# A change to a kernel

A Trainium2 kernel in Tile for eight cores. Each change is traced through the code before it is run; then its result is given, and at the end why.

## The inputs

From the reference program:

~~~python
D_MODEL = 1024
BATCH = 1
SEQ = 2048
DEPTH = 1
HEAD_DIM = 64
D_DIFF = D_MODEL // 2
D_DIL = D_MODEL - D_DIFF
DIFF_V_DIM = 2 * HEAD_DIM
N_HEADS_DIFF = D_DIFF // DIFF_V_DIM
N_HEADS_DIL = D_DIL // HEAD_DIM
D_MIX = D_DIFF + D_DIL
D_IN = 3 * D_DIFF + 3 * D_DIL
DIL_PATTERNS = ((128, 1), (512, 4), (2048, 16))
DIL_BLOCK = 64
Q_BLOCK = 128
D_FF = 4 * D_MODEL
D_PLE = 256
ROPE_THETA = 10000.0
NORM_EPS = 1e-6
SUBLN_EPS = 1e-5
NEG_INF = -1e30
kernel_name = "hybrid_diffattn_dilated_encoder_layer"
_drawn_inputs = setup_float32
def setup_float32(seed: int = 0) -> dict:
    key = jax.random.key(0)
    ks = jax.random.split(key, 20)
    f32 = jnp.float32
    nrm = lambda k, shape, s: jax.random.normal(k, shape, f32) * s
    gain = lambda k, shape: 1.0 + 0.05 * jax.random.normal(k, shape, f32)
    return {
        "x": jax.random.normal(ks[0], (BATCH, SEQ, D_MODEL), f32),
        "p": jax.random.normal(ks[1], (DEPTH, BATCH, SEQ, D_PLE), f32),
        "w_in": nrm(ks[2], (DEPTH, D_MODEL, D_IN), D_MODEL ** -0.5),
        "w_out": nrm(ks[3], (DEPTH, D_MIX, D_MODEL), D_MIX ** -0.5),
        "g_mix": gain(ks[4], (DEPTH, D_MODEL)),
        "lambda_q1": nrm(ks[5], (DEPTH, HEAD_DIM), 0.1),
        "lambda_k1": nrm(ks[6], (DEPTH, HEAD_DIM), 0.1),
        "lambda_q2": nrm(ks[7], (DEPTH, HEAD_DIM), 0.1),
        "lambda_k2": nrm(ks[8], (DEPTH, HEAD_DIM), 0.1),
        "g_subln": gain(ks[9], (DEPTH, DIFF_V_DIM)),
        "g_mlp": gain(ks[10], (DEPTH, D_MODEL)),
        "w_up": nrm(ks[11], (DEPTH, D_MODEL, D_FF), D_MODEL ** -0.5),
        "w_down": nrm(ks[12], (DEPTH, D_FF, D_MODEL), 0.5 * D_FF ** -0.5),
        "g_ple": gain(ks[13], (DEPTH, D_MODEL)),
        "w_ple_gate": nrm(ks[14], (DEPTH, D_MODEL, D_MODEL), D_MODEL ** -0.5),
        "w_ple_proj": nrm(ks[15], (DEPTH, D_PLE, D_MODEL), D_PLE ** -0.5),
        "g_final": gain(ks[16], (D_MODEL,)),
    }
def setup_float32(seed=0):
    import zlib
    import numpy as np
    out = dict(_drawn_inputs(seed))
    spreads = {}
    factors = {'lambda_q1': 8.0, 'lambda_k2': 3.149, 'g_ple': 7.338}
    for name, (base, spread) in spreads.items():
        noise = np.random.default_rng([zlib.crc32(name.encode()), seed]).standard_normal(out[name].shape)
        drawn = base * np.exp(spread * noise) if base else spread * noise
        out[name] = __import__('jax').numpy.asarray(drawn.astype(out[name].dtype))
    for name, factor in factors.items():
        out[name] = (out[name] * factor).astype(out[name].dtype)
    return out
def setup_inputs():
    return {k: jnp.asarray(v).astype(jnp.bfloat16) for k, v in setup_float32(0).items()}
~~~

## The kernel

This version passes the check below. Parts that the changes do not touch are left out, as marked.

~~~python
import math
import numpy as np
import ml_dtypes
import concourse.bass as bass
import concourse.tile as tile
from concourse import mybir
from concourse.replica_groups import get_cc_xor_peer_info
BF = mybir.dt.bfloat16
F = mybir.dt.float32
ACT = mybir.ActivationFunctionType
ALU = mybir.AluOpType
AX = mybir.AxisListType
RG = [list(range(8))]
S = 2048
D = 1024
def input_shard_spec():
    return {
        "x": (None, ("core_a", "core_b", "hbm"), None),
        "p": (None, None, ("core_a", "core_b", "hbm"), None),
    }
def _tables():
    bf = ml_dtypes.bfloat16
# ... lines 23 to 27 left out
    big = np.float32(3.3e38)
# ... lines 29 to 43 left out
def kernel(tc, ins, outs):
# ... lines 45 to 52 left out
    KB = 1024
    from contextlib import ExitStack
    with ExitStack() as st:
        ov = st.enter_context(tc.sbuf_pool(name="ov", bufs=1))
        sb = st.enter_context(tc.sbuf_pool(name="sb", bufs=1))
        wk = st.enter_context(tc.sbuf_pool(name="wk", bufs=2))
        sm = st.enter_context(tc.sbuf_pool(name="sm", bufs=4))
        pb = st.enter_context(tc.psum_pool(name="pb", bufs=4))
        po = st.enter_context(tc.psum_pool(name="po", bufs=4))
        dr = st.enter_context(tc.tile_pool(name="dr", bufs=1, space=bass.MemoryType.DRAM))
        def after(inst, prev):
            tc.add_manual_dep(
                inst.ins, prev.ins.name,
                mybir.DependencyInfo(mybir.DependencyClass.NoSync, mybir.DependencyReason.DATA), reason="order")
        loads = []
        def wload(out, in_):
            i = nc.sync.dma_start(out=out, in_=in_)
            loads.append(i)
            if len(loads) > 2:
                tc.add_manual_dep(
                    i.ins, loads[-3].ins.name,
                    mybir.DependencyInfo(mybir.DependencyClass.Sync, mybir.DependencyReason.DATA),
                    reason="bounded prefetch",
                )
            return i
        xin = sb.tile([128, 2, D], BF, name="xin")
        for c in range(2):
            nc.sync.dma_start(out=xin[:, c, :], in_=ins["x"][0, 128 * c:128 * c + 128, :])
        misc = sb.tile([128, 1280], BF, name="misc")
        nc.scalar.dma_start(out=misc[:, 0:128], in_=misc_d[:, 0:128])
        ident, m16, ma = misc[:, 0:128], misc[:, 128:256], misc[:, 256:1280]
        growa = ov.tile([8, 128], BF, name="growa", offset=121 * KB)
        grow = ov.tile([32, 128], BF, name="grow", offset=122 * KB)
        nc.vector.memset(grow[:], 0.0)
        nc.scalar.dma_start(out=growa[:], in_=ins["g_mix"][0, :].rearrange("(k p) -> k p", p=128))
        cs = ov.tile([128, 2, 256], BF, name="cs", offset=123 * KB)
# ... lines 89 to 91 left out
        for i, (n, c0) in enumerate(order):
            t = ov.tile([128, 8, 512], BF, name=f"win_{n}", offset=8 * KB * i)
# ... lines 94 to 99 left out
        lamv = ov.tile([128, 4, 64], BF, name="lamv", offset=117 * KB)
        for i, n in enumerate(["lambda_q1", "lambda_q2", "lambda_k1", "lambda_k2"]):
            nc.sync.dma_start(out=lamv[:, i, :], in_=ins[n][0, :].partition_broadcast(128))
        gfin = sb.tile([128, D], BF, name="gfin")
        nc.sync.dma_start(out=gfin[:], in_=ins["g_final"][:].partition_broadcast(128))
        prow = ov.tile([128, 2, 256], BF, name="prow", offset=116 * KB)
        nc.sync.dma_start(out=prow[:], in_=ins["p"][0, 0].rearrange("(c p) e -> p c e", c=2))
        RX, RO, R4 = 128 * KB, 136 * KB, 64 * KB
        o = RO
        def at(shape, name, dt=BF, **kw):
            nonlocal o
            t = ov.tile(shape, dt, name=name, offset=o, **kw)
            n = 2 if dt == BF else 4
            for d in shape[1:]:
                n *= d
            o += (n + 31) // 32 * 32 * kw.get("bufs", 1)
            return t
# ... lines 117 to 126 left out
        rVd = at([128, 16, 66], "rVd")
        Kd = at([66, 2560], "Kd")
        Qd = at([66, 2048], "Qd")
# ... lines 130 to 134 left out
        rK = at([66, 8, 2, 256], "rK")
        rQ = at([66, 8, 2, 2, 64], "rQ")
        rV = at([128, 8, 2, 130], "rV")
        o_pt = max(o, 116 * KB)
        assert o_pt + 12 * KB <= RX, o
        zt = ov.tile([128, 2, 64], BF, name="zt", offset=120 * KB)
        nc.vector.memset(zt[:], 0.0)
        vpad = dr.tile([2560, 64], BF, name="vpad")
# ... lines 143 to 148 left out
        w_ple = ov.tile([128, 2, D], BF, name="w_ple_s", offset=RX + 4 * KB)
        wload(w_ple[:], ins["w_ple_proj"][0].rearrange("(k p) n -> p k n", p=128))
        wtab = ov.tile([128, 3968], BF, name="wtab", offset=0)
        wload(wtab[:], win_d[:, :])
        nc.vector.memset(sV[:, :, :, 128:130], 1.0)
        def late_consts(after):
            def ms(ap, v):
                i = nc.gpsimd.memset(ap, v)
                tc.add_manual_dep(
                    i.ins, after.ins.name,
                    mybir.DependencyInfo(mybir.DependencyClass.Sync, mybir.DependencyReason.DATA), reason="norm first")
# ... lines 160 to 168 left out
        gcol = sb.tile([128, 32], F, name="gcol")
        gsub = sb.tile([128, 1], F, name="gsub")
        neglam = sb.tile([128, 1], F, name="neglam")
        def gains(src, lo, n):
            gps = po.tile([128, 32], BF, name="one")
            nc.tensor.transpose(gps[:, 0:n], src[0:n, :], ident[0:n, 0:n])
            nc.vector.tensor_copy(gcol[:, lo:lo + n], gps[:, 0:n])
        def late_gains():
            gains(grow, 8, 24)
            nc.vector.tensor_scalar(gsub[:], gcol[:, 24:25], 1.0 - (0.8 - 0.6), None, op0=ALU.mult)
            lamp = ov.tile([128, 2, 64], F, name="lamp", offset=118 * KB)
            nc.vector.tensor_tensor(lamp[:], lamv[:, 0:2, :], lamv[:, 2:4, :], op=ALU.mult)
            lams = sb.tile([128, 2], F, name="lams")
            nc.vector.tensor_reduce(lams[:], lamp[:], axis=AX.X, op=ALU.add)
            lame = sb.tile([128, 2], F, name="lame")
            nc.scalar.activation(lame[:], lams[:], ACT.Exp)
            lam_init = 0.8 - 0.6 * math.exp(0.0)
            nc.vector.scalar_tensor_tensor(neglam[:], lame[:, 1:2], -lam_init, lame[:, 0:1], op0=ALU.add, op1=ALU.subtract)
        warm = ov.tile([128, 512], BF, name="warm", offset=114 * KB + 512)
        nc.vector.memset(warm[:], 0.0)
        wps = po.tile([128, 512], F, name="one")
# ... lines 190 to 192 left out
        mhalf = sb.tile([128, 4], F, name="mhalf")
        nc.vector.memset(mhalf[:], -0.5)
        def rsqrt(out, in_, eps, n):
            t = sm.tile([128, n], F, name=f"rs_in{n}")
            nc.gpsimd.tensor_scalar(t[:], in_, eps, None, op0=ALU.add)
            nc.gpsimd.tensor_tensor(out, t[:], mhalf[:, 0:n], op=ALU.pow)
        xT = ov.tile([128, 8, 256], BF, name="xT", offset=RX)
        rx = sb.tile([128, 2], F, name="rx")
        for c in range(2):
            for n in range(2):
                tp = po.tile([128, 4, 128], BF, name="one")
# ... lines 204 to 208 left out
        ssx = sm.tile([128, 2], F, name="ssx")
        for c in range(2):
            junk = ov.tile([128, D], BF, name="junk_in", offset=124 * KB)
            nc.scalar.activation(junk[:], xin[:, c, :], ACT.Square, scale=1.0 / math.sqrt(D), accum_out=ssx[:, c:c + 1])
        rsqrt(rx[:], ssx[:], 1e-6, 2)
        rhi = sm.tile([128, 2], BF, name="rhi")
        nc.vector.tensor_copy(rhi[:], rx[:])
        rlo = sm.tile([128, 2], BF, name="rlo")
        nc.vector.tensor_tensor(rlo[:], rx[:], rhi[:], op=ALU.subtract)
        rbc = po.tile([128, 2, 128], F, name="one")
# ... lines 219 to 221 left out
        cs2 = sb.tile([128, 2, 256], BF, name="cs2")
# ... lines 223 to 226 left out
        ones2 = sb.tile([128, 2], BF, name="ones2")
# ... lines 228 to 231 left out
        def rope_block(wt):
            i = ropen[0] % 2
            ropen[0] += 1
            raw = ov.tile([128, 4, 256], BF, name=f"raw{ropen[0]}", offset=(48 + 8 * i) * KB)
            sw = ov.tile([128, 4, 256], BF, name=f"sw{ropen[0]}", offset=(50 + 8 * i) * KB)
            m1 = ov.tile([128, 4, 256], BF, name=f"m1{ropen[0]}", offset=(52 + 8 * i) * KB)
            m2 = ov.tile([128, 4, 256], BF, name=f"m2{ropen[0]}", offset=(54 + 8 * i) * KB)
            for hh in range(2):
                e = slice(2 * hh, 2 * hh + 2)
                ps = pb.tile([128, 2, 256], F, name="big")
# ... lines 242 to 245 left out
                sq = ov.tile([128, 2, 256], BF, name="sq", offset=126 * KB, bufs=2)
# ... lines 247 to 254 left out
        def a2a(dst, src, pattern):
            with tc.collective(replica_groups=RG, shared_outs=[dst], sems=1) as cc:
                (recv,) = cc.sems
                inc = cc.remote_dma_broadcast_einops(dst, src, remote_sem=recv, rearrange=pattern)
                cc.wait_inc(recv, inc, acquire=[dst])
        PAT = "R p S f -> S p R f"
# ... lines 261 to 267 left out
        def norm_cols(sq, i):
            for b in range(2):
                for c in range(2):
                    nc.tensor.matmul(nps[0][:, c, 2 * (2 * i + b):2 * (2 * i + b) + 2], sq[:, b, 128 * c:128 * c + 128], ones2[:],
                                     start=True, stop=True)
        def norm_flags():
            nm = sm.tile([128, 2], F, name="nm")
            nc.vector.tensor_reduce(nm[:], nps[0][:], axis=AX.X, op=ALU.max)
            nc.vector.tensor_tensor(nm[:], nm[:], rx[:], op=ALU.mult)
            nmb = sm.tile([128, 2], F, name="nmb")
            nc.vector.tensor_tensor(nmb[:], nm[:], rx[:], op=ALU.mult)
            nc.vector.tensor_copy(sVd[:, :, :, 64], nmb[:].unsqueeze(1).broadcast_to([128, 8, 2]))
            nc.vector.tensor_copy(sVd[:, :, :, 65], nmb[:].unsqueeze(1).broadcast_to([128, 8, 2]))
        def v_block(wt, evac):
            for c in range(2):
                ps = po.tile([128, 512], F, name="one")
                for k in range(8):
                    nc.tensor.matmul(ps[:], xT[:, k, 128 * c:128 * c + 128], wt[:, k, :], start=(k == 0), stop=(k == 7))
                evac(c, ps)
        with tc.collective(replica_groups=RG, shared_outs=[dK, dQ, dKg, dQg, dV, dVg], sems=6) as cc:
            incs = {}
            def send(i, dst, src):
                incs[i] = cc.remote_dma_broadcast_einops(dst, src, remote_sem=cc.sems[i], rearrange=PAT)
            def wait(i, dst):
                cc.wait_inc(cc.sems[i], incs[i], acquire=[dst])
            nps[0] = po.tile([128, 2, 32], F, name="one")
            m1, m2 = rope_block(win["kd"])
            sK5 = sK[:].rearrange("p (h u) m r -> p h u m r", u=2)
            for m in range(2):
                q = slice(64 * m, 64 * m + 64)
                nc.vector.tensor_tensor(sK5[:, :, 0, m, :], m1[q], m2[q], op=ALU.add)
            nc.vector.tensor_copy(sK5[:, :, 1, :, :], sK5[:, :, 0, :, :])
            send(0, dK, sK[:].rearrange("p s m r -> p s (m r)"))
            late_consts(raws[0])
            m1, m2 = rope_block(win["qd"])
            for m in range(2):
                q = slice(64 * m, 64 * m + 64)
                for c in range(2):
                    v1 = m1[q, :, 128 * c:128 * c + 128].rearrange("p h (u i) -> p h u i", u=2)
                    v2 = m2[q, :, 128 * c:128 * c + 128].rearrange("p h (u i) -> p h u i", u=2)
                    ov_ = sQ[:, :, m, c, :].rearrange("p (h u) i -> p h u i", u=2)
                    nc.vector.tensor_tensor(ov_, v1, v2, op=ALU.add)
            send(1, dQ, sQ[:].rearrange("p s m c i -> p s (m c i)"))
            for i, n, dst, rdst in ((2, "kg", sDk, dKg), (3, "qg", sDq, dQg)):
                m1, m2 = rope_block(win[n])
                d4 = dst[:].rearrange("p (b u) r -> p b u r", u=2)
                for u in range(2):
                    q = slice(64 * u, 64 * u + 64)
                    nc.vector.tensor_tensor(d4[:, :, u, :], m1[q], m2[q], op=ALU.add)
                send(i, rdst, dst[:])
            norm_flags()
            wait(0, dK)
            wait(1, dQ)
            vdl = []
            v_block(win["vg"], lambda c, ps: nc.scalar.activation(
                sVd[:, :, c, 0:64], ps[:].rearrange("p (h d) -> p h d", h=8), ACT.Copy, scale=rx[:, c:c + 1]))
            send(5, dVg, sVd[:].rearrange("p s c d -> p s (c d)"))
            v_block(win["vd"], lambda c, ps: vdl.append(nc.scalar.activation(
                sV[:, :, c, 0:128].rearrange("p (h u) d -> p h u d", u=2),
                ps[:].rearrange("p (h d) -> p h d", h=4).unsqueeze(2).broadcast_to([128, 4, 2, 128]), ACT.Copy, scale=rx[:, c:c + 1])))
            send(4, dV, sV[:].rearrange("p s c d -> p s (c d)"))
            wait(2, dKg)
            wait(3, dQg)
            wait(5, dVg)
            wait(4, dV)
        nc.gpsimd.dma_start(out=vpad[256:2304, :].rearrange("(t p) d -> p t d", p=128), in_=rVd[:, :, 0:64])
        nc.gpsimd.dma_start(out=V16[:, :, 0:64], in_=vpad[256:2304, :].rearrange("(p r) d -> p r d", r=16))
        for r in range(4):
            nc.gpsimd.dma_start(out=V4[:, :, r, 0:64], in_=vpad[:, :].rearrange("(j p r) d -> p j r d", p=128, r=4)[:, :, r, :])
        nc.gpsimd.dma_start(out=V1[:, :, 0:64], in_=vpad[192:192 + 17 * 128, :].rearrange("(j p) d -> p j d", p=128))
        late_gains()
        pT = sb.tile([128, 2, 256], BF, name="pT")
        tp = po.tile([128, 2, 256], BF, name="one")
        for c in range(2):
            for k in range(2):
                nc.tensor.transpose(tp[:, k, 128 * c:128 * c + 128], prow[:, c, 128 * k:128 * k + 128], ident)
        nc.scalar.copy(pT[:], tp[:])
        def ple_proj(c):
            ple[c] = sb.tile([128, D], BF, name=f"ple{c}")
            for n in range(2):
                ps = pb.tile([128, 512], F, name="big")
                for k in range(2):
                    nc.tensor.matmul(ps[:], pT[:, k, 128 * c:128 * c + 128], w_ple[:, k, 512 * n:512 * n + 512], start=(k == 0), stop=(k == 1))
                nc.scalar.copy(ple[c][:, 512 * n:512 * n + 512], ps[:])
        ple = [None, None]
        ple_proj(0)
        ple_proj(1)
        w_gate = sb.tile([128, 8, D], BF, name="w_gate_s")
        for hh in range(2):
            i_ = wload(w_gate[:, 4 * hh:4 * hh + 4, :], ins["w_ple_gate"][0, 512 * hh:512 * hh + 512, :].rearrange("(k p) n -> p k n", p=128))
            if hh == 0:
                tc.add_manual_dep(
                    i_.ins, vdl[-1].ins.name,
                    mybir.DependencyInfo(mybir.DependencyClass.Sync, mybir.DependencyReason.DATA), reason="exchange first")
        w_out = ov.tile([128, 8, D], BF, name="w_out_s", offset=RO)
        for hh in range(2):
            wload(w_out[:, 4 * hh:4 * hh + 4, :], ins["w_out"][0, 512 * hh:512 * hh + 512, :].rearrange("(k p) n -> p k n", p=128))
        w_up = []
        for i in range(8):
            t = ov.tile([128, 8, 512], BF, name=f"w_up{i}", offset=8 * KB * i)
            w_up.append(t)
            wload(t[:], ins["w_up"][0, :, 512 * i:512 * i + 512].rearrange("(k p) n -> p k n", p=128))
        LIM = 480.0
        fm = sm.tile([128, 1], BF, name="fm")
        nc.vector.tensor_reduce(fm[:], rVd[:, :, 64], axis=AX.X, op=ALU.max)
        fT = po.tile([1, 128], BF, name="one")
        nc.tensor.transpose(fT[:], fm[:], ident)
        f1 = sm.tile([1, 1], F, name="f1")
        nc.vector.tensor_reduce(f1[:], fT[:], axis=AX.X, op=ALU.max)
        fi = sm.tile([1, 1], mybir.dt.int32, name="fi")
        nc.vector.tensor_scalar(fi[:], f1[:], LIM, None, op0=ALU.is_gt)
        ET = mybir.EngineType
        unsafe = nc.values_load(fi[0:1, 0:1], engines=[ET.PE, ET.DVE], min_val=0, max_val=1)
        with tc.If(unsafe > 0):
            tmp = ov.tile([128, 512], F, name="wtmp", offset=o_pt + 8 * KB)
            qc = ov.tile([64, 128], BF, name="qc", offset=o_pt + 10 * KB)
            mx = ov.tile([128, 32, 4], F, name="mx", offset=o_pt + 10 * KB + 256)
            for m in range(2):
                for c in range(2):
                    for qt in range(4):
                        nc.vector.tensor_copy(qc[:].rearrange("p (s i) -> p s i", s=2), rQ[0:64, 2 * qt:2 * qt + 2, m, c, :])
                        for g in range(4):
                            ps = pb.tile([128, 512], F, name="big")
                            nc.tensor.matmul(ps[:].rearrange("p (a r) -> p a r", a=2), qc[:], rK[0:64, 2 * g:2 * g + 2, m, :], start=True, stop=True)
                            nc.vector.tensor_reduce(mx[:, 8 * m + 4 * c + qt, g:g + 1], ps[:], axis=AX.X, op=ALU.max)
            for qt in range(16):
                for g in range(4):
                    ps = pb.tile([128, 512], F, name="big")
                    nc.tensor.matmul(ps[:], Qd[0:64, 128 * qt:128 * qt + 128], Kd[0:64, 256 + 512 * g:768 + 512 * g], start=True, stop=True)
                    w0 = 1920 - 128 * qt + 512 * g
                    nc.vector.tensor_tensor(tmp[:], ps[:], wtab[:, w0:w0 + 512], op=ALU.min)
                    nc.vector.tensor_reduce(mx[:, 16 + qt, g:g + 1], tmp[:], axis=AX.X, op=ALU.max)
            m1_ = ov.tile([128, 32], F, name="m1_", offset=o_pt + 10 * KB + 768)
            nc.vector.tensor_reduce(m1_[:], mx[:], axis=AX.X, op=ALU.max)
            mhl = ov.tile([128, 2, 32], BF, name="mhl", offset=o_pt + 10 * KB + 896)
            nc.vector.tensor_scalar(mhl[:, 0, :], m1_[:], -1.0, None, op0=ALU.mult)
            nc.vector.scalar_tensor_tensor(mhl[:, 1, :], m1_[:], -1.0, mhl[:, 0, :], op0=ALU.mult, op1=ALU.subtract)
            z = ov.tile([128, 66], BF, name="z", offset=o_pt + 11 * KB)
            nc.vector.memset(z[:], 0.0)
            for i in range(32):
                nc.vector.tensor_copy(z[:, 64:66], mhl[:, :, i])
                row = po.tile([66, 128], F, name="one")
                nc.tensor.matmul(row[:], z[:], ident, start=True, stop=True)
                if i < 16:
                    m, c, qt = i // 8, i // 4 % 2, i % 4
                    nc.vector.tensor_copy(rQ[64:66, 2 * qt:2 * qt + 2, m, c, :], row[64:66, :].rearrange("p (s i) -> p s i", s=2))
                else:
                    nc.vector.tensor_copy(Qd[64:66, 128 * (i - 16):128 * (i - 16) + 128], row[64:66, :])
        rO = []
        last_so = [None]
        pending = []
        mix_in = []
        def diff_attn(c, hook=None):
            accs = [po.tile([128, 3, 129], F, name="one") for _ in range(3)]
            for a in accs:
                nc.vector.memset(a[:], 0.0)
            def acc(i):
                return accs[i // 3][:, i % 3, :]
            for t in range(16):
                if hook is not None:
                    hook(t)
                r, j = t // 2, t % 2
                pts = []
                for m in range(2):
                    sp = pb.tile([128, 512], F, name="big")
                    mm = nc.tensor.matmul(
                        sp[:].rearrange("p (s i) -> p s i", s=8),
                        rK[:, r, m, 128 * j:128 * j + 128], rQ[:, :, m, c, :], start=True, stop=True)
                    if m == 0 and pending:
                        after(mm, pending.pop(0))
                    pt = ov.tile([128, 512], BF, name="pt", offset=o_pt, bufs=8)
                    nc.scalar.activation(pt[:], sp[:], ACT.Exp, scale=0.125)
                    pts.append(pt)
                for qt in range(4):
                    for m in range(2):
                        nc.tensor.matmul(
                            acc(2 * qt + m), pts[m][:, 128 * qt:128 * qt + 128], rV[:, r, j, 0:129],
                            start=False, stop=(t == 15), skip_group_check=True)
            aS = ov.tile([128, 9, 129], F, name=f"aS{c}", offset=RX if c == 0 else 99 * KB)
            for b in range(3):
                n = 3 if b < 2 else 2
                if b == 1:
                    e_ = nc.vector.tensor_copy(aS[:, 3 * b:3 * b + n, :], accs[b][:, 0:n, :])
                else:
                    nc.scalar.copy(aS[:, 3 * b:3 * b + n, :], accs[b][:, 0:n, :])
            if mix_in:
                after(e_, mix_in[-1])
            return aS
        def diff_norm(c, aS):
            rl = sm.tile([128, 9], F, name="rl")
            nc.vector.reciprocal(rl[:, 0:8].unsqueeze(2), aS[:, 0:8, 128:129])
            rl2 = sm.tile([128, 4], F, name="rl2")
            nc.vector.tensor_scalar(rl2[:], rl[:, 0:8].rearrange("p (q m) -> p q m", m=2)[:, :, 1], neglam[:], None, op0=ALU.mult)
            od = ov.tile([128, 4, 128], F, name="od", offset=o_pt + 8 * KB)
            ss = sm.tile([128, 4], F, name="ss4")
            for qt in range(4):
                t2 = wk.tile([128, 128], F, name="t2")
                nc.vector.tensor_scalar(t2[:], aS[:, 2 * qt + 1, 0:128], rl2[:, qt:qt + 1], None, op0=ALU.mult)
                nc.vector.scalar_tensor_tensor(od[:, qt, :], aS[:, 2 * qt, 0:128], rl[:, 2 * qt:2 * qt + 1], t2[:], op0=ALU.mult, op1=ALU.add)
                junk = wk.tile([128, 128], BF, name="junk128", bufs=1)
                nc.scalar.activation(junk[:], od[:, qt, :], ACT.Square, scale=1.0 / math.sqrt(128.0), accum_out=ss[:, qt:qt + 1])
            rs = sm.tile([128, 4], F, name="rs4")
            rsqrt(rs[:], ss[:], 1e-5, 4)
            on = ov.tile([128, 4, 128], BF, name="on", offset=o_pt + 10 * KB)
            nc.vector.tensor_tensor(on[:], od[:], rs[:].unsqueeze(2).broadcast_to([128, 4, 128]), op=ALU.mult)
            tp = po.tile([128, 512], BF, name="one")
            for qt in range(4):
                nc.tensor.transpose(tp[:, 128 * qt:128 * qt + 128], on[:, qt, :], ident)
            so = ov.tile([128, 8, 64], BF, name="so", offset=o_pt + 11 * KB)
            last_so[0] = nc.vector.tensor_scalar(so[:].rearrange("p s i -> p (s i)"), tp[:], gsub[:], None, op0=ALU.mult)
            ro = sb.tile([128, 8, 64], BF, name=f"ro{c}")
            a2a(ro[:], so[:], "R p S f -> S p R f")
            rO.append(ro)
        def dil_attn(mid):
            acc = [po.tile([128, 512], F, name="one") for _ in range(4)]
            for a in acc:
                nc.vector.memset(a[:], 0.0)
            def kslice(c0, step):
                return Kd[:, c0:c0 + 127 * step + 1:step]
            def qslice(c0, step, n):
                return Qd[:, c0:c0 + (n - 1) * step + 1:step]
# ... lines 489 to 495 left out
            for rho in range(4):
                for js in ((0, 4, 1), (2, 3)):
                    g = []
                    for j in js:
                        q0 = 0 if j == 0 else 128 * (j - 1)
                        n = 128 if j in (0, 4) else 256
                        g.append((rho + 512 * j, 4, rho + 4 * q0, n, V4[:, j, rho, :]))
                    tiles.append((4, g))
            for g in [[e0, e1, mids[0]]] + [mids[i:i + 2] for i in range(1, 15, 2)]:
                tiles.append((1, [(k + off1, s, q, n, v) for (k, s, q, n, v) in g]))
            last = len(tiles) - 1
            for ti, (dil, g) in enumerate(tiles):
                if ti == 6:
                    mid()
                sp = pb.tile([128, 512], F, name="big")
                col = 0
                cols = []
                for (k0, s, q0, n, v) in g:
                    nc.tensor.matmul(sp[:, col:col + n], kslice(k0, s), qslice(q0, s, n), start=True, stop=True)
                    cols.append(col)
                    col += n
                assert col == 512
                pt_ = ov.tile([128, 512], BF, name="pt", offset=o_pt, bufs=8)
                pt = pt_[:]
                nc.scalar.activation(pt, sp[:], ACT.Exp, scale=0.125)
                if dil == 16:
                    mask = m16.unsqueeze(1).broadcast_to([128, 4, 128])
                    pv = pt.rearrange("p (a b) -> p a b", a=4)
                elif len(g) == 3:
                    mask, pv = ma[:, 0:512], pt
                else:
                    mask = ma[:, 256:512].unsqueeze(1).broadcast_to([128, 2, 256])
                    pv = pt.rearrange("p (a b) -> p a b", a=2)
                nc.vector.tensor_tensor(pv, pv, mask, op=ALU.min)
                for (k0, s, q0, n, v), c0 in zip(g, cols):
                    if dil == 16:
                        for b in range(4):
                            nc.tensor.matmul(acc[b][:, q0:q0 + 31 * 16 + 1:16], v, pt[:, c0 + 32 * b:c0 + 32 * b + 32],
                                             start=False, stop=(ti == last), skip_group_check=True)
                    elif dil == 4:
                        for a in range(n // 128):
                            b = (q0 + 4 * 128 * a) // 512
                            rho = q0 % 4
                            nc.tensor.matmul(acc[b][:, rho:rho + 127 * 4 + 1:4], v, pt[:, c0 + 128 * a:c0 + 128 * a + 128],
                                             start=False, stop=(ti == last), skip_group_check=True)
                    else:
                        if q0 // 512 == (q0 + n - 1) // 512:
                            pieces = [(0, n)]
                        else:
                            pieces = [(0, 128), (128, 128)]
                        for (a, w) in pieces:
                            b, x0 = (q0 + a) // 512, (q0 + a) % 512
                            nc.tensor.matmul(acc[b][:, x0:x0 + w], v, pt[:, c0 + a:c0 + a + w],
                                             start=False, stop=(ti == last), skip_group_check=True)
            sD = ov.tile([64, 8, 256], BF, name="sDo", offset=R4)
            dN = ov.tile([128, 2, 512], F, name="dN", offset=RX)
            dL = ov.tile([128, 2, 512], F, name="dL", offset=RX + 4 * KB)
            for b in range(4):
                q = slice(64 * (b // 2), 64 * (b // 2) + 64)
                nc.scalar.copy(dN[q, b % 2, :], acc[b][0:64, :])
                nc.vector.tensor_copy(dL[q, b % 2, :], acc[b][64:128, :])
            mixD = sb.tile([128, 4, 256], BF, name="mixD")
            def finish():
                for j in range(2):
                    rl = ov.tile([128, 512], F, name="rlD", offset=o_pt + 8 * KB)
                    nc.vector.reciprocal(rl[:], dL[:, j, :])
                    for u in range(2):
                        q = slice(64 * u, 64 * u + 64)
                        b = 2 * u + j
                        nc.vector.tensor_tensor(sD[:, 2 * b:2 * b + 2, :].rearrange("p s r -> p (s r)"), dN[q, j, :], rl[q], op=ALU.mult)
                rD = ov.tile([64, 8, 256], BF, name="rDo", offset=R4 + 4 * KB)
                a2a(rD[:], sD[:], "R p S f -> S p R f")
                r4 = rD[:].rearrange("p (j u) r -> p j u r", u=2)
                nc.vector.tensor_copy(mixD[0:64], r4[:, :, 0, :])
                mix_in.append(nc.vector.tensor_copy(mixD[64:128], r4[:, :, 1, :]))
            return mixD, finish
        h = [None, None]
        hT = [None, None]
        uT = [None, None]
        def transpose_half(hb, n, gbase, dst):
            tp = po.tile([128, 4, 128], BF, name="one")
            for k in range(4):
                mm = nc.tensor.transpose(tp[:, k, :], hb[:, 128 * k:128 * k + 128], ident)
            g = gcol[:, gbase + 4 * n:gbase + 4 * n + 4].unsqueeze(2).broadcast_to([128, 4, 128])
            nc.vector.tensor_tensor(dst[:, 4 * n:4 * n + 4, :], tp[:], g, op=ALU.mult)
            return mm
        r2 = [None, None]
        def out_half(c, n):
            if n == 0:
                h[c] = sb.tile([128, D], F, name=f"h{c}")
                hT[c] = wk.tile([128, 8, 128], BF, name="hT")
            ps = po.tile([128, 512], F, name="one")
            for k in range(8):
                lhsT = rO[c][:, 2 * k:2 * k + 2, :].rearrange("p s i -> p (s i)") if k < 4 else mixD[:, k - 4, 128 * c:128 * c + 128]
                mm = nc.tensor.matmul(ps[:], lhsT, w_out[:, k, 512 * n:512 * n + 512], start=(k == 0), stop=(k == 7))
            s_ = slice(512 * n, 512 * n + 512)
            hb = wk.tile([128, 512], BF, name="hb")
            nc.vector.tensor_tensor(hb[:], ps[:], xin[:, c, s_], op=ALU.add)
            nc.vector.tensor_tensor(h[c][:, s_], ps[:], xin[:, c, s_], op=ALU.add)
            return mm, transpose_half(hb, n, 8, hT[c])
        def sumsq(c):
            ss = sm.tile([128, 2], F, name="ss2")
            for n in range(2):
                junk = wk.tile([128, 512], BF, name="junk512", bufs=1)
                nc.scalar.activation(junk[:], h[c][:, 512 * n:512 * n + 512], ACT.Square, scale=1.0 / math.sqrt(D), accum_out=ss[:, n:n + 1])
            return ss
        def out_norm(c):
            ss = sumsq(c)
            t = sm.tile([128, 1], F, name="r2in")
            nc.vector.tensor_scalar(t[:], ss[:, 0:1], ss[:, 1:2], 1e-6, op0=ALU.add, op1=ALU.add)
            r2[c] = sb.tile([128, 1], F, name=f"r2_{c}")
            nc.vector.reciprocal(r2[c][:], t[:])
        def up(c, mid=None, at=4):
            uT[c] = ov.tile([128, 32, 128], BF, name=f"uT{c}", offset=RX if c == 0 else RO)
            for f in range(8):
                if f == at and mid is not None:
                    mid()
                ps = po.tile([128, 4, 128], F, name="one")
                for b in range(4):
                    for k in range(8):
                        nc.tensor.matmul(ps[:, b, :], w_up[f][:, k, 128 * b:128 * b + 128], hT[c][:, k, :], start=(k == 0), stop=(k == 7))
                rl = wk.tile([128, 4, 128], BF, name="relu")
                nc.scalar.activation(rl[:], ps[:], ACT.Relu)
                nc.vector.tensor_tensor(uT[c][:, 4 * f:4 * f + 4, :], rl[:], rl[:], op=ALU.mult)
        DN = list(range(8, 16)) + list(range(0, 8)) + list(range(16, 32))
        hT2 = [None, None]
        gps_ = [None, None]
        rg = [None, None]
        def rstd_row(c):
            ss = sumsq(c)
            t = sm.tile([128, 1], F, name="rgin")
            nc.gpsimd.tensor_scalar(t[:], ss[:, 0:1], ss[:, 1:2], 1e-6, op0=ALU.add, op1=ALU.add)
            r = sm.tile([128, 1], F, name="rg")
            nc.gpsimd.tensor_tensor(r[:], t[:], mhalf[:, 0:1], op=ALU.pow)
            return r
        def down(c):
            hT2[c] = wk.tile([128, 8, 128], BF, name="hT")
            for n in range(2):
                ps = pb.tile([128, 512], F, name="big")[:]
                for k in DN:
                    nc.tensor.matmul(ps, uT[c][:, k, :], w_dn[k // 4][:, k % 4, 512 * n:512 * n + 512], start=(k == DN[0]), stop=(k == DN[-1]))
                s_ = slice(512 * n, 512 * n + 512)
                hb = wk.tile([128, 512], BF, name="hb")
                nc.vector.scalar_tensor_tensor(hb[:], ps, r2[c][:], h[c][:, s_], op0=ALU.mult, op1=ALU.add)
                if n == 0:
                    transpose_half(hb, n, 16, hT2[c])
                nc.vector.scalar_tensor_tensor(h[c][:, s_], ps, r2[c][:], h[c][:, s_], op0=ALU.mult, op1=ALU.add)
            rg[c] = rstd_row(c)
            return lambda: transpose_half(hb, 1, 16, hT2[c])
        def gate_mm(c, kk):
            if kk == 0:
                gps_[c] = [po.tile([128, 512], F, name="one") for n in range(2)]
            if True:
                for n in range(2):
                    for k in range(4 * kk, 4 * kk + 4):
                        nc.tensor.matmul(gps_[c][n][:], hT2[c][:, k, :], w_gate[:, k, 512 * n:512 * n + 512],
                                         start=(k == 0), stop=(k == 7))
        def gate_post(c, cc):
            sg = ov.tile([128, D], BF, name=f"sg{c}", offset=RO + (12 + 2 * c) * KB)
            for n in range(2):
                s_ = slice(512 * n, 512 * n + 512)
                nc.scalar.activation(sg[:, s_], gps_[c][n][:], ACT.Sigmoid, scale=rg[c][:])
                nc.vector.tensor_tensor(sg[:, s_], sg[:, s_], ple[c][:, s_], op=ALU.mult)
                nc.vector.tensor_tensor(h[c][:, s_], h[c][:, s_], sg[:, s_], op=ALU.add)
            r = rstd_row(c)
            ob = ov.tile([128, D], BF, name=f"ob{c}", offset=RO + (8 + 2 * c) * KB)
            for n in range(2):
                s_ = slice(512 * n, 512 * n + 512)
                nc.vector.scalar_tensor_tensor(ob[:, s_], h[c][:, s_], r[:], gfin[:, s_], op0=ALU.mult, op1=ALU.mult)
            for arm in tc.SwitchCoreId([mybir.EngineType.Pool]):
                me = arm.logical % 8
                base = arm.logical - me
                if me:
                    to = get_cc_xor_peer_info(arm.logical, me, node_id_4=arm.node_id_4)
                    near = me < 4
                    ga = gas[c][0 if near else 1]
                    cc.remote_dma(ga[:, me - 1 if near else me - 4, :], ob[:], remote_sem=cc.sems[2 * c + (not near)],
                                  pid=to.peer_pid, routing_id=to.peer_routing_id, dma_engine_mask=to.peer_dma_mask)
                else:
                    if c == 0:
                        cc.wait_entry_barrier(synchronizes=[g[:] for gg in gas for g in gg])
                    for i, rs_ in enumerate((range(1, 4), range(4, 8))):
                        n = sum(bin(get_cc_xor_peer_info(base + r_, r_, node_id_4=arm.node_id_4).peer_dma_mask).count("1")
                                for r_ in rs_)
                        cc.wait_inc(cc.sems[2 * c + i], n, acquire=[gas[c][i][:]])
            with tc.If(pid_sp == 0):
                o4 = outs[0][0].rearrange("(r c p) d -> p r c d", r=8, c=2)
                nc.sync.dma_start(out=o4[:, 0, c, :], in_=ob[:])
                nc.sync.dma_start(out=o4[:, 1:4, c, :], in_=gas[c][0][:])
                nc.sync.dma_start(out=o4[:, 4:8, c, :], in_=gas[c][1][:])
        aS0 = diff_attn(0)
        mixD, dil_finish = dil_attn(lambda: diff_norm(0, aS0))
        w_dn = [None] * 8
        def load_dn(i):
            t = ov.tile([128, 4, D], BF, name=f"w_dn{i}", offset=(64 + 8 * i) * KB)
            w_dn[i] = t
            return wload(t[:], ins["w_down"][0, 512 * i:512 * i + 512, :].rearrange("(k p) n -> p k n", p=128))
        for i in (2, 3):
            load_dn(i)
        def hook(t):
            if t == 1:
                dil_finish()
                load_dn(1)
                load_dn(0)
            if t == 11:
                mm0, tr0 = out_half(0, 0)
                mm1, tr1 = out_half(0, 1)
                out_norm(0)
                pending.extend([mm0, mm1, tr0, tr1])
        aS1 = diff_attn(1, hook=hook)
        up(0, lambda: diff_norm(1, aS1))
        for i in (4, 5, 6, 7):
            d = load_dn(i)
            tc.add_manual_dep(
                d.ins, last_so[0].ins.name,
                mybir.DependencyInfo(mybir.DependencyClass.Sync, mybir.DependencyReason.DATA), reason="exchange first")
        out_half(1, 0)
        out_half(1, 1)
        out_norm(1)
        fin = down(0)
        up(1, fin, at=1)
        gas = [[ov.tile([128, 3 + i, D], BF, name=f"ga{c}{i}", offset=(16 * c + 6 * i) * KB) for i in range(2)] for c in range(2)]
# ... lines 718 to 727 left out
~~~

## The check

Each version is built for the chip and then run in the instruction-level simulator with its race detector on. The run must end, and the outputs must be finite and agree with the reference within bounds. A version can fail by a data race, a semaphore race, a deadlock, NaN or inf, wrong values, a read of memory that it has not written, or a refusal by the build. The simulator fills memory that was never written with NaN and refuses most reads of bytes that still belong to an earlier tile. Tile gives a tile its slot at its first write; tiles of one tag take their slots in the order in which the code first writes them, while other ready work may be reordered; a deadlock over slots is found when the kernel is built.

## Change 1, to the kernel above

~~~diff
--- before.py
+++ after.py
@@ -330,7 +330,7 @@
             wait(3, dQg)
             wait(5, dVg)
             wait(4, dV)
-        nc.gpsimd.dma_start(out=vpad[256:2304, :].rearrange("(t p) d -> p t d", p=128), in_=rVd[:, :, 0:64])
+        vst = nc.gpsimd.dma_start(out=vpad[256:2304, :].rearrange("(t p) d -> p t d", p=128), in_=rVd[:, :, 0:64])
         nc.gpsimd.dma_start(out=V16[:, :, 0:64], in_=vpad[256:2304, :].rearrange("(p r) d -> p r d", r=16))
         for r in range(4):
             nc.gpsimd.dma_start(out=V4[:, :, r, 0:64], in_=vpad[:, :].rearrange("(j p r) d -> p j r d", p=128, r=4)[:, :, r, :])
@@ -342,63 +342,63 @@
             for k in range(2):
                 nc.tensor.transpose(tp[:, k, 128 * c:128 * c + 128], prow[:, c, 128 * k:128 * k + 128], ident)
         nc.scalar.copy(pT[:], tp[:])
-        def ple_proj(c):
+        def ple_proj(c, prev=None):
             ple[c] = sb.tile([128, D], BF, name=f"ple{c}")
             for n in range(2):
                 ps = pb.tile([128, 512], F, name="big")
                 for k in range(2):
-                    nc.tensor.matmul(ps[:], pT[:, k, 128 * c:128 * c + 128], w_ple[:, k, 512 * n:512 * n + 512], start=(k == 0), stop=(k == 1))
+                    mm = nc.tensor.matmul(ps[:], pT[:, k, 128 * c:128 * c + 128], w_ple[:, k, 512 * n:512 * n + 512], start=(k == 0), stop=(k == 1))
+                    if prev is not None and n == 0 and k == 0:
+                        after(mm, prev)
                 nc.scalar.copy(ple[c][:, 512 * n:512 * n + 512], ps[:])
         ple = [None, None]
         ple_proj(0)
-        ple_proj(1)
-        w_gate = sb.tile([128, 8, D], BF, name="w_gate_s")
+        LIM = 0.0
+        fm = sm.tile([128, 1], BF, name="fm")
+        nc.vector.tensor_reduce(fm[:], rVd[:, :, 64], axis=AX.X, op=ALU.max)
+        fT = po.tile([1, 128], BF, name="one")
+        fT_mm = nc.tensor.transpose(fT[:], fm[:], ident)
+        f1 = sm.tile([1, 1], F, name="f1")
+        nc.vector.tensor_reduce(f1[:], fT[:], axis=AX.X, op=ALU.max)
+        fi = sm.tile([1, 1], mybir.dt.int32, name="fi")
+        nc.vector.tensor_scalar(fi[:], f1[:], LIM, None, op0=ALU.is_gt)
+        ple_proj(1, fT_mm)
+        w_out = ov.tile([128, 8, D], BF, name="w_out_s", offset=RO)
         for hh in range(2):
-            i_ = wload(w_gate[:, 4 * hh:4 * hh + 4, :], ins["w_ple_gate"][0, 512 * hh:512 * hh + 512, :].rearrange("(k p) n -> p k n", p=128))
+            i_ = wload(w_out[:, 4 * hh:4 * hh + 4, :], ins["w_out"][0, 512 * hh:512 * hh + 512, :].rearrange("(k p) n -> p k n", p=128))
             if hh == 0:
                 tc.add_manual_dep(
-                    i_.ins, vdl[-1].ins.name,
+                    i_.ins, vst.ins.name,
                     mybir.DependencyInfo(mybir.DependencyClass.Sync, mybir.DependencyReason.DATA), reason="exchange first")
-        w_out = ov.tile([128, 8, D], BF, name="w_out_s", offset=RO)
-        for hh in range(2):
-            wload(w_out[:, 4 * hh:4 * hh + 4, :], ins["w_out"][0, 512 * hh:512 * hh + 512, :].rearrange("(k p) n -> p k n", p=128))
         w_up = []
         for i in range(8):
             t = ov.tile([128, 8, 512], BF, name=f"w_up{i}", offset=8 * KB * i)
             w_up.append(t)
             wload(t[:], ins["w_up"][0, :, 512 * i:512 * i + 512].rearrange("(k p) n -> p k n", p=128))
-        LIM = 480.0
-        fm = sm.tile([128, 1], BF, name="fm")
-        nc.vector.tensor_reduce(fm[:], rVd[:, :, 64], axis=AX.X, op=ALU.max)
-        fT = po.tile([1, 128], BF, name="one")
-        nc.tensor.transpose(fT[:], fm[:], ident)
-        f1 = sm.tile([1, 1], F, name="f1")
-        nc.vector.tensor_reduce(f1[:], fT[:], axis=AX.X, op=ALU.max)
-        fi = sm.tile([1, 1], mybir.dt.int32, name="fi")
-        nc.vector.tensor_scalar(fi[:], f1[:], LIM, None, op0=ALU.is_gt)
+        w_gate = sb.tile([128, 8, D], BF, name="w_gate_s")
+        for hh in range(2):
+            wload(w_gate[:, 4 * hh:4 * hh + 4, :], ins["w_ple_gate"][0, 512 * hh:512 * hh + 512, :].rearrange("(k p) n -> p k n", p=128))
         ET = mybir.EngineType
-        unsafe = nc.values_load(fi[0:1, 0:1], engines=[ET.PE, ET.DVE], min_val=0, max_val=1)
+        unsafe = nc.values_load(fi[0:1, 0:1], engines=[ET.PE, ET.DVE, ET.Activation], min_val=0, max_val=1)
         with tc.If(unsafe > 0):
-            tmp = ov.tile([128, 512], F, name="wtmp", offset=o_pt + 8 * KB)
+            tmp = ov.tile([128, 4, 512], F, name="wtmp", offset=8 * KB)
             qc = ov.tile([64, 128], BF, name="qc", offset=o_pt + 10 * KB)
-            mx = ov.tile([128, 32, 4], F, name="mx", offset=o_pt + 10 * KB + 256)
-            for m in range(2):
-                for c in range(2):
-                    for qt in range(4):
-                        nc.vector.tensor_copy(qc[:].rearrange("p (s i) -> p s i", s=2), rQ[0:64, 2 * qt:2 * qt + 2, m, c, :])
-                        for g in range(4):
-                            ps = pb.tile([128, 512], F, name="big")
-                            nc.tensor.matmul(ps[:].rearrange("p (a r) -> p a r", a=2), qc[:], rK[0:64, 2 * g:2 * g + 2, m, :], start=True, stop=True)
-                            nc.vector.tensor_reduce(mx[:, 8 * m + 4 * c + qt, g:g + 1], ps[:], axis=AX.X, op=ALU.max)
+            m1_ = ov.tile([128, 32], F, name="m1_", offset=o_pt + 10 * KB + 768)
+            for i in range(16):
+                m, c, qt = i // 8, i // 4 % 2, i % 4
+                nc.scalar.copy(qc[:].rearrange("p (s i) -> p s i", s=2), rQ[0:64, 2 * qt:2 * qt + 2, m, c, :])
+                for g in range(4):
+                    ps = pb.tile([128, 512], F, name="big")
+                    nc.tensor.matmul(ps[:].rearrange("p (a r) -> p a r", a=2), qc[:], rK[0:64, 2 * g:2 * g + 2, m, :], start=True, stop=True)
+                    nc.scalar.copy(tmp[:, g, :], ps[:])
+                nc.vector.tensor_reduce(m1_[:, i:i + 1], tmp[:].rearrange("p a b -> p (a b)"), axis=AX.X, op=ALU.max)
             for qt in range(16):
                 for g in range(4):
                     ps = pb.tile([128, 512], F, name="big")
                     nc.tensor.matmul(ps[:], Qd[0:64, 128 * qt:128 * qt + 128], Kd[0:64, 256 + 512 * g:768 + 512 * g], start=True, stop=True)
                     w0 = 1920 - 128 * qt + 512 * g
-                    nc.vector.tensor_tensor(tmp[:], ps[:], wtab[:, w0:w0 + 512], op=ALU.min)
-                    nc.vector.tensor_reduce(mx[:, 16 + qt, g:g + 1], tmp[:], axis=AX.X, op=ALU.max)
-            m1_ = ov.tile([128, 32], F, name="m1_", offset=o_pt + 10 * KB + 768)
-            nc.vector.tensor_reduce(m1_[:], mx[:], axis=AX.X, op=ALU.max)
+                    nc.vector.tensor_tensor(tmp[:, g, :], ps[:], wtab[:, w0:w0 + 512], op=ALU.min)
+                nc.vector.tensor_reduce(m1_[:, 16 + qt:17 + qt], tmp[:].rearrange("p a b -> p (a b)"), axis=AX.X, op=ALU.max)
             mhl = ov.tile([128, 2, 32], BF, name="mhl", offset=o_pt + 10 * KB + 896)
             nc.vector.tensor_scalar(mhl[:, 0, :], m1_[:], -1.0, None, op0=ALU.mult)
             nc.vector.scalar_tensor_tensor(mhl[:, 1, :], m1_[:], -1.0, mhl[:, 0, :], op0=ALU.mult, op1=ALU.subtract)
@@ -410,9 +410,9 @@
                 nc.tensor.matmul(row[:], z[:], ident, start=True, stop=True)
                 if i < 16:
                     m, c, qt = i // 8, i // 4 % 2, i % 4
-                    nc.vector.tensor_copy(rQ[64:66, 2 * qt:2 * qt + 2, m, c, :], row[64:66, :].rearrange("p (s i) -> p s i", s=2))
+                    nc.scalar.copy(rQ[64:66, 2 * qt:2 * qt + 2, m, c, :], row[64:66, :].rearrange("p (s i) -> p s i", s=2))
                 else:
-                    nc.vector.tensor_copy(Qd[64:66, 128 * (i - 16):128 * (i - 16) + 128], row[64:66, :])
+                    nc.scalar.copy(Qd[64:66, 128 * (i - 16):128 * (i - 16) + 128], row[64:66, :])
         rO = []
         last_so = [None]
         pending = []
@@ -552,7 +552,7 @@
             dL = ov.tile([128, 2, 512], F, name="dL", offset=RX + 4 * KB)
             for b in range(4):
                 q = slice(64 * (b // 2), 64 * (b // 2) + 64)
-                nc.scalar.copy(dN[q, b % 2, :], acc[b][0:64, :])
+                (nc.scalar.copy if b % 2 else nc.vector.tensor_copy)(dN[q, b % 2, :], acc[b][0:64, :])
                 nc.vector.tensor_copy(dL[q, b % 2, :], acc[b][64:128, :])
             mixD = sb.tile([128, 4, 256], BF, name="mixD")
             def finish():
@@ -642,26 +642,35 @@
                 nc.vector.scalar_tensor_tensor(h[c][:, s_], ps, r2[c][:], h[c][:, s_], op0=ALU.mult, op1=ALU.add)
             rg[c] = rstd_row(c)
             return lambda: transpose_half(hb, 1, 16, hT2[c])
+        GP = [(0, 512), (512, 768), (768, 1024)]
         def gate_mm(c, kk):
             if kk == 0:
-                gps_[c] = [po.tile([128, 512], F, name="one") for n in range(2)]
-            if True:
-                for n in range(2):
-                    for k in range(4 * kk, 4 * kk + 4):
-                        nc.tensor.matmul(gps_[c][n][:], hT2[c][:, k, :], w_gate[:, k, 512 * n:512 * n + 512],
-                                         start=(k == 0), stop=(k == 7))
+                gps_[c] = [po.tile([128, b_ - a_], F, name="one") for a_, b_ in GP]
+            for (a_, b_), ps in zip(GP, gps_[c]):
+                for k in range(4 * kk, 4 * kk + 4):
+                    nc.tensor.matmul(ps[:], hT2[c][:, k, :], w_gate[:, k, a_:b_], start=(k == 0), stop=(k == 7))
         def gate_post(c, cc):
             sg = ov.tile([128, D], BF, name=f"sg{c}", offset=RO + (12 + 2 * c) * KB)
+            hg = ov.tile([128, D], F, name=f"hg{c}", offset=32 * KB + 4 * c * KB)
+            ss = sm.tile([128, 3], F, name="ss3")
+            for i, (a_, b_) in enumerate(GP):
+                s_ = slice(a_, b_)
+                nc.scalar.activation(sg[:, s_], gps_[c][i][:], ACT.Sigmoid, scale=rg[c][:])
+                nc.vector.tensor_tensor(sg[:, s_], sg[:, s_], ple[c][:, s_], op=ALU.mult)
+                nc.vector.tensor_tensor(h[c][:, s_], h[c][:, s_], sg[:, s_], op=ALU.add)
+                junk = wk.tile([128, 512], BF, name="junk512", bufs=1)
+                nc.scalar.activation(junk[:, 0:b_ - a_], h[c][:, s_], ACT.Square, scale=1.0 / math.sqrt(D), accum_out=ss[:, i:i + 1])
+            t = sm.tile([128, 1], F, name="rgin")
+            nc.gpsimd.tensor_tensor(t[:], ss[:, 0:1], ss[:, 1:2], op=ALU.add)
+            nc.gpsimd.tensor_scalar(t[:], t[:], ss[:, 2:3], 1e-6, op0=ALU.add, op1=ALU.add)
+            r = sm.tile([128, 1], F, name="rg")
+            nc.gpsimd.tensor_tensor(r[:], t[:], mhalf[:, 0:1], op=ALU.pow)
             for n in range(2):
                 s_ = slice(512 * n, 512 * n + 512)
-                nc.scalar.activation(sg[:, s_], gps_[c][n][:], ACT.Sigmoid, scale=rg[c][:])
-                nc.vector.tensor_tensor(sg[:, s_], sg[:, s_], ple[c][:, s_], op=ALU.mult)
-                nc.vector.tensor_tensor(h[c][:, s_], h[c][:, s_], sg[:, s_], op=ALU.add)
-            r = rstd_row(c)
+                nc.vector.tensor_tensor(hg[:, s_], h[c][:, s_], gfin[:, s_], op=ALU.mult)
             ob = ov.tile([128, D], BF, name=f"ob{c}", offset=RO + (8 + 2 * c) * KB)
-            for n in range(2):
-                s_ = slice(512 * n, 512 * n + 512)
-                nc.vector.scalar_tensor_tensor(ob[:, s_], h[c][:, s_], r[:], gfin[:, s_], op0=ALU.mult, op1=ALU.mult)
+            nc.vector.tensor_scalar(ob[:, 0:512], hg[:, 0:512], r[:], None, op0=ALU.mult)
+            nc.scalar.activation(ob[:, 512:1024], hg[:, 512:1024], ACT.Copy, scale=r[:])
             for arm in tc.SwitchCoreId([mybir.EngineType.Pool]):
                 me = arm.logical % 8
                 base = arm.logical - me
~~~

### Trace

1. The hunks in diff order.
 - The `vpad` store gets the name `vst`.
 - `ple_proj` takes `prev` and adds a NoSync edge on its first matmul.
 - `LIM` becomes 0.0, and the flag arithmetic (`fm`, `fT`, `f1`, `fi`) moves between `ple_proj(0)` and `ple_proj(1)`.
 - Load order becomes `w_out`, `w_up`, `w_gate`; the first `w_out` half waits for `vst`.
 - `values_load` adds Activation. In the branch, `wtmp` becomes [128, 4, 512] F at 8 KB, `mx` disappears, and some copies go to ScalarE.
 - `dN` copies alternate between engines.
 - The gate is cut into three PSUM tiles of tag `one`. `gate_post` adds `hg` at 32 KB and `ss3`, and splits the final scaling.

2. `vst` and names. `after(mm, prev)` inside `ple_proj` refers to the outer helper; the `late_consts` parameter `after` is local there. `fT_mm` exists before `ple_proj(1, fT_mm)`. Both instructions are on TensorE, and `fT_mm` needs only `fm`, hence `rVd`, already received by `wait(5, dVg)`. No path leads from `ple_proj(1)` back to `fT`.

3. `LIM = 0.0`. The flag is a maximum of norm products carried in column 64 of `rVd`, so it is positive for ordinary data and the branch is taken on every core. Is the result then different? The branch fills rows 64:66 of `rQ` and `Qd` with minus the row maximum as bf16 high and low parts. This scales numerator and denominator of the softmax alike. The ones in the K rows are set in lines that are left out. The branch is mathematically neutral, so this is no stub with a wrong answer.

4. Branch arithmetic. For i = 0, (m, c, qt) = (0,0,0); i = 7 gives (0,1,3); i = 15 gives (1,1,3). These match the later readback. `m1_[:, i:i+1]` covers 0..15, and `16+qt` covers 16..31, so all 32 columns are written before `mhl`. Each reduction spans 2048 keys, four blocks of 512, all four written first. `qc` lies at o_pt+10240..10496, `m1_` at +11008..11136, `mhl` at +11136..11264, and `z` at +11264: disjoint. ScalarE copies PSUM row 64:66 to SBUF partitions 64:66 and is now listed in `values_load`. Values and operands hold.

5. Load chain. Entry i waits for entry i-2 by `loads[-3]`. In the new list: ..., `w_ple`, `wtab`, `w_out`a, `w_out`b, `w_up0`, `w_up1`, ... So `w_out`a waits for `w_ple` and `vst`; `w_out`b for `wtab`; `w_up0` for `w_out`a; `w_up1` for `w_out`b; `w_up2` for `w_up0`. `w_gate` waits on `w_up6` and `w_up7`, and `w_dn2` on the first `w_gate` half. `w_gate` has its own `sb` place and is needed only at the end. The lost `vdl` wait is covered by a later one, since `vst` follows the exchange.

6. What does `wtmp` displace? It has 4*512*4 = 8192 bytes at 8192..16384. `wtab` is 3968*2 = 7936 bytes at 0..7936, so the two are clear of each other. `w_up1` is 8*512*2 = 8192 bytes at offset 8*1 KB: 8192..16384. That is exactly `wtmp`'s range. Earlier the temporary sat at o_pt+8 KB and touched no `w_up` tile.

7. Does something force `w_up1` behind the branch? `w_up0` at 0 overlaps `wtab`, which the branch reads, so `w_up0` cannot take its bytes until the branch is done. `w_up2` is held through it. `w_up1` is not: its predecessor is `w_out`b, not `w_up0`. Its former occupant is a `win` tile, released after the projections. The load is on the Sync queue, which is not an engine of the branch, and stands earlier in the code than the branch. Its remaining condition is `w_out`b, which waits for `wtab` and for the released send buffers at RO; `vst` gates only `w_out`a explicitly. Nothing printed places it after the branch.

8. Consequence if `w_up1` takes its slot first. `wtmp`'s first write, `nc.scalar.copy(tmp[:, g, :], ps[:])`, needs `w_up1` released. The last reader of `w_up1` is `up(1, ...)`, which needs `hT[1]`, from `out_half(1, ...)`, from `ro1`, from `diff_attn(1)`, which reads `rQ`. The branch writes `rQ[64:66]`, after `wtmp`. The circle closes: branch, attention, `up(1)`, release of `w_up1`, branch. It is found at the build. In the other order, `wtmp` first, `w_up1` simply waits and all is well.

9. Which order is likely? The names differ, so no tag order applies. The load has the earlier code position and is ready when `w_out`b is done; the branch needs the flag chain, a transpose, two reductions and a register load on three engines. The branch could still win if load completion counts in the schedule, because `w_out`b moves 1 MiB. The Trainium skill does not say which is chosen.

10. `dN`: VectorE copies `acc[0][0:64]` to 0:64 and `acc[2][0:64]` to 64:128; the existing `dL` copies already shift partitions this way. Every `dN` quarter is written once.

11. Gate: widths 512, 256, 256 of fp32 each fit one bank, one tile each, so the `start` flags clear no sibling. Three tiles plus one transpose tile make four `one` slots; the second core-half waits on `gate_post(0)` reads. The calling lines 718–727 are left out. `hg0` at 32768..36864 and `hg1` at 36864..40960 lie over `w_up4`, released after `up(1)`; `gas` ends at 30 KB, so they do not meet.

12. `gate_post` arithmetic: three sums are added, then eps, then the power. GpSimd touches only SBUF. `hg` is fully written before the two halves of `ob`, and `ob` is full before the sends. Added `sm` space is four small buffers.

13. Weighing: all arithmetic and the gate hold. The one exposed place is `wtmp` on `w_up1`'s bytes, with a load that is free to go first and a release that depends on the branch. The forecast is a slot deadlock at build, with a pass possible if the branch claims the bytes before the load.

Verdict before the run: it deadlocks (chance of passing: 40 in 100).

### Result

The version deadlocked.

~~~text
concourse.bass_interp.DeadlockException: Deadlock detected!
Tile wtmp_678 (needed by I-677, BassTileConditionalBlock from kernel.py::383) is waiting for a slot of tag 'offset=8192 bytes=8192 bufs=1 align_bytes=32' of pool 'ov' (bufs=1); all of that tag's slots are held by w_up1_648.
Tile w_up0_646 (needed by I-647, InstDMACopy from kernel.py::69) is waiting for a slot of tag 'offset=0 bytes=8192 bufs=1 align_bytes=32' of pool 'ov' (bufs=1); live tiles on the bytes of that tag's free slots: wtab_180.
Tile w_dn3_1827 (needed by I-1828, InstDMACopy from kernel.py::69) is waiting for a slot of tag 'offset=90112 bytes=8192 bufs=1 align_bytes=32' of pool 'ov' (bufs=1); live tiles on the bytes of that tag's free slots: V16_165, V1_163, V4_164.
If the tiles on a line above must be live at the same time, raise bufs= for their tag or give some of them another tag.
If tiles on the same bytes must be live at the same time, give one of them other bytes, for example with offset= or a larger ring window.
Core 0, ins I-651, InstDMACopy from kernel.py::69 deadlocked waiting for instruction I-647, InstDMACopy from kernel.py::69 to complete in instruction I-651
Core 0, ins I-655, InstDMACopy from kernel.py::69 deadlocked waiting for instruction I-651, InstDMACopy from kernel.py::69 to complete in instruction I-655
Core 0, ins I-1249, InstMemset from kernel.py::423 deadlocked waiting for instruction I-1244, InstMatmult from kernel.py::410 to start in instruction I-1249
Core 0, ins I-1250, InstMemset from kernel.py::423 deadlocked waiting for instruction I-1249, InstMemset from kernel.py::423 to start in instruction I-1250
Core 0, ins I-1251, InstMemset from kernel.py::423 deadlocked waiting for instruction I-1250, InstMemset from kernel.py::423 to start in instruction I-1251
Core 0, ins I-1253, InstMatmult from kernel.py::433 deadlocked waiting for instruction I-1129, InstTensorCopy from kernel.py::413 to complete in instruction I-1253
[cut]
~~~

## Trying a fix

Step 8 holds: `wtmp_678` needs the 8192 bytes at offset 8192, held by `w_up1_648`. Overlapping placed tiles keep program order, so `w_up1` must come first. The repair needs 8 KB free before attention: exactly the later ring of eight 1 KB `pt` tiles at `o_pt`.

~~~diff
--- before.py
+++ after.py
@@ -382,5 +382,5 @@
         unsafe = nc.values_load(fi[0:1, 0:1], engines=[ET.PE, ET.DVE, ET.Activation], min_val=0, max_val=1)
         with tc.If(unsafe > 0):
-            tmp = ov.tile([128, 4, 512], F, name="wtmp", offset=8 * KB)
+            tmp = ov.tile([128, 4, 512], F, name="wtmp", offset=o_pt)
             qc = ov.tile([64, 128], BF, name="qc", offset=o_pt + 10 * KB)
             m1_ = ov.tile([128, 32], F, name="m1_", offset=o_pt + 10 * KB + 768)
~~~

`wtmp` now ends at `o_pt + 8 * KB`, below `qc` at `o_pt + 10 * KB`. Earlier tiles there, such as `prow`, `lamv` and `lamp`, have their printed readers before the branch, and `pt` is first written after it. `w_up1` no longer blocks the branch. The remaining risk is a fault this one hid: three gate tiles of tag `one` against four slots, with the calls left out. That lowers the chance only moderately. Chance of passing: 80 in 100.

The patched version passed the check.

The run confirms that the slot deadlock is gone and that the values agree; the patched version was not run on a chip. The patch cures the fault and keeps the whole change. It adds no wait that matters: attention, which writes the `pt` tiles, already needs the rows of `rQ` from the branch. For `zt`, `growa` and `cs`, which share these bytes, that rests on left-out lines. The gate hunk was not tested alone.

## Why change 1 failed

The rule that decides the case: of tiles placed by offset that overlap, Tile keeps the first writes in program order, each waiting for the last use of the earlier tiles on its bytes. It is settled from the source of the tools, and the message agrees with it. The order was therefore fixed by the code, not by which side was ready first. Before the change, `wtmp` took 2 KB at `o_pt + 8 * KB`, where no earlier tile had its last use behind the branch.

On a chip. The build stops while the instructions are being ordered, so no program exists and nothing reaches a chip.

On a chip. The build stops while the instructions are being ordered, so no program exists and nothing reaches a chip.

The trace in hindsight. Steps 6 and 8 decided it. The load chain of step 5 holds. Its last sentence claims more than the printed lines show: `vst` reads only `rVd`, so the wait that its data brings is `wait(5, dVg)`, not the `vd` block, which `vdl` had covered. Step 9 left the order open as a guess, with different names and readiness as the ground; program order on the shared bytes settles it, so readiness could not have let the branch win, and the pass allowed for in step 13 was not possible. Steps 3 and 11 rested on left-out lines. The failing run does not test steps 10 to 12; the patched version carries those lines and passed.

To carry over. When a change moves a scratch tile to a fixed offset, list every tile on those bytes and check that none written earlier in the code is released only after the code that needs the scratch.
